# A change to a kernel

A Trainium2 kernel in raw Bass. Each change is traced through the code before it is run; then its result is given, and at the end why.

## The inputs

From the reference program:

~~~python
D_MODEL = 1024
BATCH = 1
SEQ = 512
DEPTH = 1
POOL_WIDTH = D_MODEL // 2
POOL_WINDOWS = (2, 4, 8, 16)
N_POOL_GROUPS = len(POOL_WINDOWS)
POOL_GROUP = POOL_WIDTH // N_POOL_GROUPS
N_HEADS = 8
HEAD_DIM = 64
ATTN_WIDTH = N_HEADS * HEAD_DIM
MOBA_BLOCK = 256
MOBA_TOPK = 3
Q_CHUNK = 32
D_FF = 4 * D_MODEL
N_BRANCHES = 2
IN_WIDTH = POOL_WIDTH + 3 * ATTN_WIDTH + N_BRANCHES * D_MODEL
EPS = 1e-6
NEG = -1e30
CHUNK = 64
D_CONV = D_MODEL
CONV_WIDTH = 31
SSM_EXPAND = 2
D_INNER = SSM_EXPAND * D_MODEL
N_SSM_HEADS = D_INNER // HEAD_DIM
D_STATE = 128
N_GROUPS = 4
SSM_CONV_WIDTH = 4
D_XBC = D_INNER + 2 * N_GROUPS * D_STATE
D_FF_2 = ((8 * D_MODEL // 3 + 255) // 256) * 256
IN_COLS = 2 * D_CONV + D_INNER + D_XBC + N_SSM_HEADS + 2 * D_MODEL
NORM_EPS = 1e-6
LN_EPS = 1e-5
_drawn_inputs = setup_inputs
def setup_inputs(seed=0):
    out = dict(first_inputs(seed))
    for name, value in second_inputs(seed + 1).items():
        if name != "x":
            out[name + "_2"] = value
    return out
def setup_inputs(seed=0):
    import zlib
    import numpy as np
    out = dict(_drawn_inputs(seed))
    spreads = {}
    factors = {'norm_mix_pre': 2.92,
     'b_gate': 8.0,
     'pool_scale': 3.743,
     'norm_mix_post': 3.606,
     'norm_mlp_pre': 4.129,
     'norm_mlp_post': 12.375,
     'b_ada_mix_2': 8.0,
     'norm_mix_w_2': 3.515,
     'conv_dw_b_2': 42.42,
     'conv_ln_w_2': 24.13,
     'conv_ln_b_2': 200.0,
     'ssm_conv_b_2': 59.146,
     'd_skip_2': 200.0,
     'ssm_norm_w_2': 18.254,
     'b_ada_ffn_2': 24.077,
     'norm_ffn_w_2': 8.0}
    for name, (base, spread) in spreads.items():
        noise = np.random.default_rng([zlib.crc32(name.encode()), seed]).standard_normal(out[name].shape)
        drawn = base * np.exp(spread * noise) if base else spread * noise
        out[name] = __import__('jax').numpy.asarray(drawn.astype(out[name].dtype))
    for name, factor in factors.items():
        out[name] = (out[name] * factor).astype(out[name].dtype)
    return out
~~~

## The kernel

This version passes the check below. Parts that the changes do not touch are left out, as marked.

~~~python
from contextlib import ExitStack
import numpy as np
import concourse.bass as bass
from concourse import mybir
F32 = mybir.dt.float32
F32R = mybir.dt.float32r
ACT = mybir.ActivationFunctionType
ALU = mybir.AluOpType
AX = mybir.AxisListType
P = 128
S = 512
D = 1024
KC = D // P
# ... lines 14 to 16 left out
QT = S // P
PANEL = 16 * P
MASKED = 1e33
LOW_PIECES = 4
# ... lines 21 to 23 left out
CONV_TAPS = 31
# ... lines 25 to 36 left out
P_WOUT = P_BRANCH + 4
P_MLP = P_WOUT + 4
# ... lines 39 to 50 left out
T_WOUT = T_BRANCH + 16
T_MLP = T_WOUT + 8
# ... lines 53 to 59 left out
T_FFN = T_WOUT2 + 8
# ... lines 61 to 77 left out
def build(nc, x_in, w_in, cols_in, poolw_in, ada_in, c_in, out):
# ... lines 79 to 84 left out
    with ExitStack() as ctx:
# ... lines 86 to 89 left out
        gemm_bank = [ctx.enter_context(nc.psum_tensor(f"gemm_bank{b}", [P, S], F32)) for b in range(4)]
        aux = [ctx.enter_context(nc.psum_tensor(f"aux_bank{b}", [P, S], F32)) for b in range(4)]
        raw = [sb(f"w_raw{s}", [P, PANEL]) for s in range(2)]
        whi = [sb(f"w_hi{s}", [P, PANEL], F32R) for s in range(2)]
        wlo = [sb(f"w_lo{s}", [P, PANEL], F32R) for s in range(2)]
        h = sb("h", [P, KC, S])
        a_hi = sb("a_hi", [P, KC, S], F32R)
        a_raw = sb("a_raw", [P, KC, S])
        a_lo = nc.alloc_sbuf_tensor_at("a_lo", [P, KC, S], F32R, offset=nc.sbuf_base - KC * S * 4)
        CHUNK = S * 4
        b_at = nc.sbuf_base
        scratch = sb("scratch", [P, 16, S])
        b_hi = nc.alloc_sbuf_tensor_at("b_hi", [P, KC, S], F32R, offset=b_at)
        b_lo = nc.alloc_sbuf_tensor_at("b_lo", [P, KC, S], F32R, offset=b_at + KC * CHUNK)
        b_raw = scratch[:, KC:2 * KC, :]
        arena_at = nc.sbuf_base
        arena = sb("arena", [P, 32, S])
# ... lines 107 to 139 left out
        sq_acc = acc31[:, 0, :]
# ... lines 141 to 157 left out
        shift_row = arena[0:2, 28, 0:2 * P]
# ... lines 159 to 180 left out
        y_sq = [sq[:, 0, :], sq[:, 1, :], tmp[:, 0, :], tmp[:, 1, :]]
        r_row = acc31[:, 1, :]
        cross = acc31[:, 1, :]
        cross_sum = row_b[:, 1, :]
        gained_sq = [tmp[:, 0, :], tmp[:, 1, :]]
        gained_sum = acc31[:, 0, :]
# ... lines 187 to 193 stand in the diff
        ident = sb("ident", [P, P])
        ones = sb("ones", [P, P])
        eps = sb("eps", [P, 2])
        table_out = sb("table_out", [P, 8])
        slopes = sb("slopes", [P, HEADS])
        recip_count = sb("recip_count", [P, 16])
# ... lines 200 to 205 left out
        w_hi_ready = sem("w_hi_ready")
        w_lo_ready = sem("w_lo_ready")
        tile_done = sem("tile_done")
        bank_free = [sem(f"bank_free{b}") for b in range(4)]
# ... lines 210 to 220 left out
        sq_ready = sem("sq_ready")
        sum_done = sem("sum_done")
# ... lines 223 to 229 left out
        a_hi_ready = sem("a_hi_ready")
        a_lo_ready = sem("a_lo_ready")
        b_hi_ready = sem("b_hi_ready")
        b_lo_ready = sem("b_lo_ready")
# ... lines 234 to 250 left out
        relu_ready = sem("relu_ready")
# ... lines 252 to 280 left out
        sq_total = sem("sq_total")
# ... lines 282 to 347 left out
        NEW_ORDER = (0, 1, 2, 4, 6, 3, 5, 7)
# ... lines 349 to 358 left out
        def _(sp):
# ... lines 360 to 368 left out
            with sp.Fori(1, P_END // 2) as i:
                for s in range(2):
                    sp.wait_ge(w_lo_ready, 2 * i + s - 1)
                    sp.dma_start(raw[s][:, :], w_in[bass.ds(2 * i + s, 1)].rearrange("a p n -> (a p) n")) \
                        .then_inc(w_loaded[s], 16)
            if P_END % 2:
                sp.wait_ge(w_lo_ready, P_END - 2)
                sp.dma_start(raw[0][:, :], w_in[P_END - 1]).then_inc(w_loaded[0], 16)
            parts = [(0, k, k + 2) for k in (0, 2, 4, 6)] + [(1, 0, 2), (1, 2, 4), (1, 4, 6), (1, 6, 7), (1, 7, 8)]
            for n, first, end in parts:
                sp.wait_ge(out_raw, KC * n + end)
                sp.dma_start(out[:, first:end, HALF[n]], a_raw[:, first:end, HALF[n]]).then_inc(out_done, 16)
            sp.wait_ge(out_done, 16 * len(parts))
        @block.gpsimd
        def _(pool):
            pool.memset(ones[:, :], 1.0).then_inc(const_step, 1)
            pool.wait_ge(const_step, 1)
            pool.affine_select(out=ident[:, :], in_=ones[:, :], compare_op=ALU.is_equal, fill=0.0, base=0,
# ... lines 387 to 394 left out
            pool.affine_select(out=causal[:, :], in_=ones[:, :], compare_op=ALU.is_ge, fill=0.0, base=0,
                               pattern=[[1, P]], channel_multiplier=-1).then_inc(consts, 1)
            def low_parts(i, s, pieces=range(LOW_PIECES)):
                if 0 in pieces:
                    pool.wait_ge(w_loaded[s], 16 * i + 16)
                    pool.wait_ge(w_hi_ready, 2 * i + s + 1)
                for q in pieces:
                    w = slice(q * PANEL // LOW_PIECES, (q + 1) * PANEL // LOW_PIECES)
                    ins = pool.tensor_tensor(wlo[s][:, w], raw[s][:, w], whi[s][:, w].bitcast(F32), ALU.subtract)
                    if q == LOW_PIECES - 1:
                        ins.then_inc(w_lo_ready, 1)
            def panels_of(at, until):
                with pool.Fori(at, until) as i:
                    low_parts(i, 0)
                    low_parts(i, 1)
# ... lines 410 to 422 stand in the diff
                pool.tensor_tensor(h[:, k, :], h[:, k, :], step3[k % 3], ALU.add).then_inc(h_ready, 1)
            panels_of(P_DT // 2 + 1, P_CONV // 2)
            low_parts(P_CONV // 2, 0)
            for k in range(1, 4):
                pool.wait_ge(sq_ready, SQ_LN + k + 1)
                if k >= 2:
                    pool.wait_ge(ln_low_step, k - 1)
                pool.tensor_tensor(ln_sq[:, 0, :], ln_sq[:, 0, :], ln_sq[:, k, :], ALU.add).then_inc(ln_low_step, 1)
            low_parts(P_CONV // 2, 1)
            panels_of(P_CONV // 2 + 1, P_END // 2)
            if P_END % 2:
                low_parts(P_END // 2, 0)
        @block.tensor
        def _(pe):
            def high_products(bank, slot, blocks, hi, lo, ready=None, of=slice(None)):
                for n, (blk, k) in list(enumerate(blocks))[of]:
                    if ready is not None:
                        pe.wait_ge(ready[0], ready[1] + n)
                    w = slice(blk * P, blk * P + P)
                    pe.matmul(gemm_bank[bank][:, :], whi[slot][:, w], hi[:, k, :], start=(n == 0), stop=False)
                    pe.matmul(gemm_bank[bank][:, :], whi[slot][:, w], lo[:, k, :], start=False, stop=False)
            def low_products(bank, slot, blocks, hi):
                last = len(blocks) - 1
                for n, (blk, k) in enumerate(blocks):
                    mm = pe.matmul(gemm_bank[bank][:, :], wlo[slot][:, blk * P:blk * P + P], hi[:, k, :],
                                   start=False, stop=(n == last))
                mm.then_inc(tile_done, 1)
            def tile_high(i, panel, t, p_it, t_it, blocks, hi, lo, ready=None, first=False, of=slice(None)):
                if first:
                    pe.wait_ge(w_hi_ready, panel + p_it * i + 1)
                pe.wait_ge(bank_free[t % 4], t // 4 + 1 + (t_it // 4) * i)
                high_products(t % 4, panel % 2, blocks, hi, lo, ready, of)
            def tile_low(i, panel, t, p_it, blocks, hi, first=False):
                if first:
                    pe.wait_ge(w_lo_ready, panel + p_it * i + 1)
                low_products(t % 4, panel % 2, blocks, hi)
            def tile(i, panel, t, p_it, t_it, blocks, hi, lo, ready=None, first=False):
                tile_high(i, panel, t, p_it, t_it, blocks, hi, lo, ready, first)
                tile_low(i, panel, t, p_it, blocks, hi, first)
            def tile_pair(tiles, hi, lo, hi_ready, lo_ready, low_weights_first):
                for n in range(len(tiles[0][5])):
                    pe.wait_ge(hi_ready[0], hi_ready[1] + n)
                    for i, panel, t, p_it, t_it, blocks in tiles:
                        blk, k = blocks[n]
                        w = slice(blk * P, blk * P + P)
                        if n == 0:
                            pe.wait_ge(w_hi_ready, panel + p_it * i + 1)
                            pe.wait_ge(bank_free[t % 4], t // 4 + 1 + (t_it // 4) * i)
                        pe.matmul(gemm_bank[t % 4][:, :], whi[panel % 2][:, w], hi[:, k, :], start=(n == 0), stop=False)
                        if low_weights_first:
                            if n == 0:
                                pe.wait_ge(w_lo_ready, panel + p_it * i + 1)
                            pe.matmul(gemm_bank[t % 4][:, :], wlo[panel % 2][:, w], hi[:, k, :], start=False, stop=False)
                if not low_weights_first:
                    for i, panel, t, p_it, t_it, blocks in tiles:
                        pe.wait_ge(w_lo_ready, panel + p_it * i + 1)
                        for blk, k in blocks:
                            pe.matmul(gemm_bank[t % 4][:, :], wlo[panel % 2][:, blk * P:blk * P + P], hi[:, k, :],
                                      start=False, stop=False)
                last = len(tiles[0][5]) - 1
                for n in range(last + 1):
                    pe.wait_ge(lo_ready[0], lo_ready[1] + n)
                    for i, panel, t, p_it, t_it, blocks in tiles:
                        blk, k = blocks[n]
                        mm = pe.matmul(gemm_bank[t % 4][:, :], whi[panel % 2][:, blk * P:blk * P + P], lo[:, k, :],
                                       start=False, stop=(n == last))
                        if n == last:
                            mm.then_inc(tile_done, 1)
            def wide(j):
                return [(2 * k + j % 2, k) for k in range(KC)]
            def spread(n):
                pe.wait_ge(rinv_ready, n + 1)
                for j in range(QT):
                    mm = pe.matmul(aux[1][:, j * P:(j + 1) * P], rinv[:, j:j + 1].to_broadcast([P, P]), ident[:, :],
                                   start=True, stop=True)
                mm.then_inc(r_ready, 1)
# ... lines 499 to 502 left out
            def first_pair():
# ... lines 504 to 507 left out
                def highs(n):
                    if n < FIRST_PIECES - 1:
                        pe.wait_ge(w_part_ready, n + 1)
                    else:
                        pe.wait_ge(w_hi_ready, 1)
                    for k in chunks(n):
                        pe.wait_ge(a_hi_ready, k + 1)
# ... lines 515 to 517 left out
                def lows(n):
                    for k in chunks(n):
                        pe.wait_ge(a_lo_ready, k + 1)
                        for t in range(2):
                            pe.matmul(gemm_bank[t][:, :], whi[0][:, block(k, t)], a_lo[:, k, :], start=False, stop=False)
                def low_weights(n):
                    last = n == FIRST_PIECES - 1
                    if last:
                        pe.wait_ge(w_lo_ready, 1)
                    else:
                        pe.wait_ge(w_low_part, n + 1)
                    for t in range(2):
# ... lines 530 to 532 left out
                        if last:
                            mm.then_inc(tile_done, 1)
# ... lines 535 to 540 left out
            def first_sums():
# ... lines 542 to 545 left out
                mm.then_inc(sum_done, 1)
            def pair_of_heads(i, first):
# ... lines 548 to 582 left out
                def values():
                    pe.wait_ge(t_read, 9 * i + 9)
                    pe.wait_ge(b_lo_ready, i + 1)
# ... lines 586 to 646 left out
            with pe.Fori(0, 2) as i:
                tile_pair([(i, P_WOUT, T_WOUT + j, 2, 4, wide(j)) for j in range(2)], a_hi, a_lo,
                          (a_hi_ready, KC + 1), (a_lo_ready, KC + 1), True)
                for j in range(2, 4):
                    tile(i, P_WOUT + j // 2, T_WOUT + j, 2, 4, wide(j), a_hi, a_lo, first=j % 2 == 0)
# ... lines 652 to 654 left out
            def sums_of_sum(steps, squares_made=None):
# ... lines 656 to 660 left out
                for n, of in enumerate(parts):
                    for j in range(QT):
                        mm = pe.matmul(aux[0][:, j:j + 1], of[:, j * P:(j + 1) * P], ones[:, 0:1],
                                       start=(n == 0 and j == 0), stop=(n == len(parts) - 1 and j == QT - 1),
                                       skip_group_check=True)
                mm.then_inc(sum_done, 1)
            def keep_products(bank, count):
                for _ in range(count):
                    pe.matmul(aux[bank][:, :], whi[P_MLP % 2][:, 0:P], whi[P_MLP % 2][:, 0:S], start=True, stop=True)
            pe.wait_ge(w_hi_ready, P_MLP + 1)
            keep_products(1, 6)
            sums_of_sum(9)
            keep_products(1, 3)
            spread(1)
            for j in range(QT):
# ... lines 676 to 696 stand in the diff
                for j in range(2, 8):
                    tile(i, P_MLP + 4 + j // 2, T_MLP + 8 + j, 8, 16, wide(j), b_hi, b_lo, first=j % 2 == 0)
            def sums_of_parts():
                pe.wait_ge(sq_sum_step, 17)
                pe.wait_ge(gained_step, KC - 2)
                pe.wait_ge(cross_step, 2 * (KC - 2) + 1)
                for n, of in ((0, sq_sum), (1, gained_sum), (2, cross_sum)):
                    for j in range(QT):
                        mm = pe.matmul(aux[0][:, 3 * j + n:3 * j + n + 1], of[:, j * P:(j + 1) * P], ones[:, 0:1],
                                       start=(n == 0 and j == 0), stop=False, skip_group_check=True)
                mm.then_inc(early_sums, 1)
            def sums_of_last():
                pe.wait_ge(cross_step, 2 * (KC - 2) + 2)
                for j in range(QT):
                    pe.matmul(aux[0][:, 3 * j + 2:3 * j + 3], cross[:, j * P:(j + 1) * P], ones[:, 0:1],
                              start=False, stop=False, skip_group_check=True)
                pe.wait_ge(ysq_ready, 16)
                for j in range(QT):
                    mm = pe.matmul(aux[0][:, 3 * j:3 * j + 2], sq[:, 1, j * P:(j + 1) * P], one_gain2[:, :],
                                   start=False, stop=(j == QT - 1), skip_group_check=True)
                mm.then_inc(sum_done, 2)
            mlp(0, True)
            with pe.Fori(1, MLP_GROUPS) as i:
                mlp(i, False)
# ... lines 721 to 723 left out
            spread(3)
# ... lines 725 to 730 left out
            def first_three():
                three = [(P_DT, T_DT, 0), (P_GRP, T_GRP, 0), (P_GRP, T_GRP + 1, 1)]
                for k in range(KC):
                    pe.wait_ge(a_hi_ready, 3 * KC + k + 1)
                    for panel, t, j in three:
                        w = slice((2 * k + j) * P, (2 * k + j + 1) * P)
                        if k == 0:
                            pe.wait_ge(w_hi_ready, panel + 1)
                            pe.wait_ge(bank_free[t % 4], t // 4 + 1)
                        pe.matmul(gemm_bank[t % 4][:, :], whi[panel % 2][:, w], a_hi[:, k, :], start=(k == 0), stop=False)
                        if k == 0:
                            pe.wait_ge(w_lo_ready, panel + 1)
                        pe.matmul(gemm_bank[t % 4][:, :], wlo[panel % 2][:, w], a_hi[:, k, :], start=False, stop=False)
                for tiles in (three[:1], three[1:]):
                    for k in range(KC):
                        pe.wait_ge(a_lo_ready, 3 * KC + k + 1)
                        for panel, t, j in tiles:
# ... lines 748 to 750 left out
                            if k == KC - 1:
                                mm.then_inc(tile_done, 1)
# ... lines 753 to 872 left out
            def token_sums(parts, signal):
                for n, of in enumerate(parts):
                    for j in range(QT):
                        mm = pe.matmul(aux[0][:, j:j + 1], of[:, j * P:(j + 1) * P], ones[:, 0:1],
                                       start=(n == 0 and j == 0), stop=(n == len(parts) - 1 and j == QT - 1),
                                       skip_group_check=True)
# ... lines 879 to 882 left out
            pe.matmul(aux[1][:, :], ones[:, :], u_sum, start=True, stop=True).then_inc(mean_spread, 1)
# ... lines 884 to 944 left out
            def first_ffn_pair():
                slot = P_FFN % 2
                for k in range(KC):
                    pe.wait_ge(a_hi_ready, A_USE_FFN + k + 1)
                    for t in (T_FFN, T_FFN + 1):
                        w = slice((2 * k + t - T_FFN) * P, (2 * k + t - T_FFN + 1) * P)
                        if k == 0:
                            pe.wait_ge(w_hi_ready, P_FFN + 1)
                            pe.wait_ge(bank_free[t % 4], t // 4 + 1)
                        pe.matmul(gemm_bank[t % 4][:, :], whi[slot][:, w], a_hi[:, k, :], start=(k == 0), stop=False)
                        if k == 0:
                            pe.wait_ge(w_lo_ready, P_FFN + 1)
                        pe.matmul(gemm_bank[t % 4][:, :], wlo[slot][:, w], a_hi[:, k, :], start=False, stop=False)
                    if k == 4:
# ... lines 959 to 962 left out
                        mm.then_inc(sum_done, 1)
# ... lines 964 to 971 left out
                for k in range(KC):
                    pe.wait_ge(a_lo_ready, A_USE_FFN + k + 1)
                    for t in (T_FFN, T_FFN + 1):
# ... lines 975 to 977 left out
                        if k == KC - 1:
                            mm.then_inc(tile_done, 1)
# ... lines 980 to 1015 left out
            def low_half(bank, half):
# ... lines 1017 to 1019 left out
                mm.then_inc(tile_done, 1)
# ... lines 1021 to 1034 left out
            pe.wait_ge(w_hi_ready, p_last + 1)
# ... lines 1036 to 1039 left out
            pe.wait_ge(w_lo_ready, p_last + 1)
# ... lines 1041 to 1043 left out
            last_sums(sq[:, 1, :], (0, 1), True).then_inc(sum_done, 1)
# ... lines 1045 to 1052 left out
            last_sums(sq[:, 1, :], (2, 3), True).then_inc(sum_done, 1)
# ... lines 1054 to 1056 left out
        def _(act):
            def round_weights(i, panel, p_it, tile_t, t_it):
                act.wait_ge(w_loaded[panel % 2], 16 * (panel // 2 + 1) + 16 * (p_it // 2) * i)
                if tile_t:
                    act.wait_ge(tile_done, tile_t + t_it * i)
                act.activation(whi[panel % 2][:, :], raw[panel % 2][:, :], ACT.Copy).then_inc(w_hi_ready, 1)
# ... lines 1063 to 1067 left out
            def roots(n, sem_, value, e=0):
                act.wait_ge(sem_, value)
# ... lines 1070 to 1074 left out
            def first_square(k):
                act.activation(first_sq[:, k, :], h[:, k, :], ACT.Square).then_inc(sq_ready, 1)
# ... lines 1077 to 1079 left out
            for n in range(FIRST_PIECES):
                part = first_piece(n)
                act.wait_ge(w_part_loaded[n] if n < FIRST_PIECES - 1 else w_loaded[0], 16)
                act.activation(whi[0][:, part], raw[0][:, part], ACT.Copy) \
                    .then_inc(w_part_ready if n < FIRST_PIECES - 1 else w_hi_ready, 1)
                for k in (2 * n, 2 * n + 1):
                    act.wait_ge(x_loaded[k], 16)
                    act.activation(a_hi[:, k, :], h[:, k, :], ACT.Identity, scale=col("norm_mix_pre", k)) \
                        .then_inc(a_hi_ready, 1)
# ... lines 1089 to 1093 left out
            with act.Fori(0, PAIRS) as i:
# ... lines 1095 to 1118 left out
                act.activation(chunk(b_hi, i), aux[3][:, :], ACT.Copy).then_inc(b_hi_ready, 1)
# ... lines 1120 to 1122 left out
            for m in range(KC):
# ... lines 1124 to 1126 left out
                act.wait_ge(tile_done, T_BRANCH + m + 1)
                act.activation(y_attn[:, m, :], gemm_bank[m % 4][:, :], ACT.Copy).then_inc(bank_free[m % 4], 1)
                if m % 4 == 3:
                    round_weights(0, P_BRANCH + 2 + m // 4, 0, T_BRANCH + m + 1, 0)
            for g4 in range(4):
                act.wait_ge(einsum_done, g4 + 1)
                act.activation(b_hi[:, 4 + g4, :], aux[g4][:, :], ACT.Identity, scale=col("pool_scale", g4)) \
                    .then_inc(b_hi_ready, 1)
            for m in range(KC):
                act.wait_ge(m_ready, m + 1)
                act.activation(a_hi[:, m, :], a_raw[:, m, :], ACT.Copy).then_inc(a_hi_ready, 1)
                if m % 4 == 3:
                    round_weights(0, P_WOUT + m // 4, 0, T_BRANCH + 8 + m + 1, 0)
# ... lines 1140 to 1143 left out
            for i in range(2):
                for j in range(4):
                    act.wait_ge(tile_done, T_WOUT + 4 * i + j + 1)
                    act.wait_ge(sq_sum_step, 4 * i + max(j, 1))
                    act.activation(sq[:, j % 2, :], gemm_bank[(T_WOUT + j) % 4][:, :], ACT.Square).then_inc(ysq_ready, 1)
                    act.activation(chunk(y, 4 * i + j), gemm_bank[(T_WOUT + j) % 4][:, :], ACT.Identity,
                                   scale=col("norm_mix_post", 4 * i + j)).then_inc(bank_free[(T_WOUT + j) % 4], 1)
                    if 4 * i + j in (1, 3, 5):
                        round_weights(i, P_WOUT + 2 + j // 2, 2, T_WOUT + j + 1, 4)
            roots(1, sum_done, 2)
            round_weights(0, P_MLP + 1, 0, T_MLP, 0)
            act.wait_ge(r_second, 1)
            act.activation(r_row, aux[0][:, :], ACT.Copy).then_inc(r_copied, 1)
            for n, k in enumerate(NEW_ORDER):
# ... lines 1158 to 1166 stand in the diff
                act.wait_ge(ada_used, ADA_PIECES * i + n)
                load_ada(ADA_PIECES * i + n + ADA_SLOTS - 1, (n + ADA_SLOTS - 1) % ADA_SLOTS)
            def mlp(i, first, last):
# ... lines 1170 to 1176 stand in the diff
                    if first and j in (1, 2):
                        load_ada(j + 1, j + 1)
                    if 1 <= n < ADA_PIECES - ADA_DOWN[not first] and not (last and n > ADA_PIECES - ADA_SLOTS):
                        next_ada(i, n)
                    if first and j == 1:
                        round_weights(0, P_MLP + 3, 0, T_MLP + 4, 0)
                    elif j % 2 == 1 and not (first and j == 3):
                        round_weights(i, P_MLP + 2 + j // 2, 8, t + 1, 16)
                for j in range(8):
                    t = T_MLP + 8 + j
                    late = ADA_DOWN[not first]
                    if j <= late and not last:
                        next_ada(i, ADA_PIECES - late + j)
                    if last:
                        act.wait_ge(y_step, 8 * i + j + 1)
                        act.wait_ge(sq_sum_step, 10 + max(j - 1, 0))
                        act.activation(sq[:, j % 2, :], y[:, j, :], ACT.Square).then_inc(ysq_ready, 1)
                        if j < KC - 1:
                            if j >= 3:
                                act.wait_ge(gained_step, j - 2)
                            act.activation(gained_sq[j % 2] if j else gained_part, y[:, j, :], ACT.Square,
                                           scale=col("norm_mlp_post", j)).then_inc(sq_ready, 1)
                    if j % 2 == 1:
                        round_weights(i, P_MLP + 6 + j // 2, 8, t + 1, 16)
            mlp(0, True, False)
            with act.Fori(1, MLP_GROUPS - 1) as i:
                mlp(i, False, False)
            mlp(MLP_GROUPS - 1, False, True)
            act.wait_ge(sum_done, 4)
# ... lines 1206 to 1209 left out
            def operand_shifted(n, shift):
                for k in range(KC):
                    act.wait_ge(pre_raw, KC * (n - 2) + k + 1)
                    act.activation(a_hi[:, k, :], a_raw[:, k, :], ACT.Identity, bias=mod[:, shift + k:shift + k + 1]) \
                        .then_inc(a_hi_ready, 1)
# ... lines 1215 to 1218 left out
            act.wait_ge(tile_done, T_DT + 1)
# ... lines 1220 to 1233 left out
            def ssm_group(i, first, last):
                def grp_round(j):
                    round_weights(i, P_GRP + j // 2 + 2, 8, T_GRP + j + 1, 16)
                def bank_of(j):
                    act.wait_ge(tile_done, T_GRP + 16 * i + j + 1)
# ... lines 1239 to 1356 left out
            for k in range(KC):
                act.wait_ge(centered, k + 1)
                act.activation(ln_sq[:, k, :], conv_u[:, k, :], ACT.Square).then_inc(sq_ready, 1)
# ... lines 1360 to 1364 left out
            def store_gate(j):
                t = T_GATE + j
                act.wait_ge(tile_done, t + 1)
                act.activation(g_ssm[:, j, :], gemm_bank[t % 4][:, :], ACT.Copy).then_inc(bank_free[t % 4], 1)
            def silu_value(k):
                value = b_raw[:, k, :]
                act.wait_ge(b_hi_ready, B_USE_CONV + k + 1)
                act.activation(value, value, ACT.Silu, bias=col("conv_ln_b", k)).then_inc(ln_silu, 1)
            def silu_operand(k):
                act.wait_ge(ln_raw, k + 1)
                act.activation(b_hi[:, k, :], b_raw[:, k, :], ACT.Silu, bias=col("conv_ln_b", k)).then_inc(b_hi_ready, 1)
# ... lines 1376 to 1390 left out
            def group_squares(m):
                for k in range(4 * m, 4 * m + 4):
                    if m and k == 4 * m:
                        act.wait_ge(sq_read, m)
                    act.activation(y_sq[k % 4], y_ssm[:, k, :], ACT.Square).then_inc(sq_ready, 1)
# ... lines 1396 to 1412 left out
            for m in range(2):
                for j in range(2):
                    t = T_GATE2 + 2 * m + j
                    act.wait_ge(tile_done, t + 1)
# ... lines 1417 to 1419 left out
                for k in range(4 * m, 4 * m + 4):
                    act.wait_ge(yop_raw, k + 1)
                    act.activation(b_hi[:, k, :], b_raw[:, k, :], ACT.Copy).then_inc(b_hi_ready, 1)
            for k in range(KC):
                act.wait_ge(yop_raw, KC + k + 1)
                act.activation(a_hi[:, k, :], a_raw[:, k, :], ACT.Copy).then_inc(a_hi_ready, 1)
            for m in range(4):
                for j in range(2):
                    t = T_SSM + 2 * m + j
                    act.wait_ge(tile_done, t + 1)
                    act.activation(ssm_out[:, 2 * m + j, :], gemm_bank[t % 4][:, :], ACT.Copy).then_inc(bank_free[t % 4], 1)
                after(P_SSM + m, T_SSM + 2 * m)
            for m in range(4):
                for k in range(2 * m, 2 * m + 2):
                    act.wait_ge(merged, k + 1)
                    act.activation(b_hi[:, k, :], b_raw[:, k, :], ACT.Copy).then_inc(b_hi_ready, 1)
# ... lines 1436 to 1439 left out
            for k in range(KC):
                act.wait_ge(h_ready, 2 * KC + k + 1)
                act.wait_ge(sq_sum_step, 18 + max(k - 1, 0))
                act.activation(sq[:, k % 2, :], h[:, k, :], ACT.Square).then_inc(ysq_ready, 1)
                act.activation(a_hi[:, k, :], h[:, k, :], ACT.Identity, scale=gain2[:, KC + k:KC + k + 1]) \
                    .then_inc(a_hi_ready, 1)
# ... lines 1446 to 1455 left out
            def ffn_up(grp, i, j, p_it, t_it, n_it):
                p, t = P_FFN + grp * (FC + 8) + j, T_FFN + grp * (2 * FC + 8) + 2 * j
                n = FC * grp + j + n_it * i
                if grp or j:
                    act.wait_ge(tile_done, t + t_it * i + 1)
# ... lines 1461 to 1474 left out
            for grp in range(FFN_GROUPS):
# ... lines 1476 to 1482 left out
                for k in range(KC if grp < FFN_GROUPS - 1 else KC - 1):
                    if grp == FFN_GROUPS - 1:
                        act.wait_ge(h_ready, 4 * KC + k + 1)
                        act.wait_ge(sq_sum_step, 26 + max(k - 1, 0))
                        act.activation(sq[:, k % 2, :], h[:, k, :], ACT.Square).then_inc(ysq_ready, 1)
                    if p0 + k + 2 < P_END:
                        round_weights(0, p0 + k + 2, 0, t0 + k + 1, 0)
            for n, half in enumerate(HALF):
# ... lines 1491 to 1494 left out
                act.activation(sq[:, 1, half], h[:, KC - 1, half], ACT.Square).then_inc(ysq_ready, 1)
                act.wait_ge(sum_done, 8 + n)
# ... lines 1497 to 1499 left out
        def _(dve):
# ... lines 1501 to 1505 left out
            def normed_shifted(n, q, base, part):
# ... lines 1507 to 1512 left out
                for k in range(KC):
                    dve.wait_ge(a_hi_ready, base + k + 1)
                    dve.scalar_tensor_tensor(a_lo[:, k, :], a_raw[:, k, :],
                                             mod[:, 24 * part + k:24 * part + k + 1], a_hi[:, k, :].bitcast(F32),
                                             ALU.add, ALU.subtract).then_inc(a_lo_ready, 1)
            def low_parts(use, gain, chunks=range(KC)):
                for k in chunks:
                    dve.wait_ge(a_hi_ready, use + k + 1)
                    dve.scalar_tensor_tensor(a_lo[:, k, :], h[:, k, :], col(gain, k), a_hi[:, k, :].bitcast(F32),
                                             ALU.mult, ALU.subtract).then_inc(a_lo_ready, 1)
            def root_row(n):
# ... lines 1524 to 1527 left out
                dve.tensor_copy(r_row, aux[1][:, :]).then_inc(r_row_ready, 1)
                dve.wait_ge(r_row_ready, n // 2 + 1)
            for b in range(4):
                dve.sem_inc(bank_free[b], 1)
            dve.sem_inc(b_lo_ready, 1)
# ... lines 1533 to 1538 left out
            for n in range(FIRST_PIECES):
# ... lines 1540 to 1543 left out
                dve.wait_ge(w_hi_ready if last else w_part_ready, 1 if last else n + 1)
                ins = dve.tensor_tensor(wlo[0][:, part], raw[0][:, part], whi[0][:, part].bitcast(F32), ALU.subtract)
                ins.then_inc(w_lo_ready if last else w_low_part, 1)
# ... lines 1547 to 1549 left out
            dve.tensor_tensor(sq_acc, first_sq[:, 6, :], first_sq[:, 7, :], ALU.add).then_inc(added[0], 1)
            for k in range(6):
                dve.wait_ge(sq_ready, k + 1)
                dve.wait_ge(added[0], k + 1)
                dve.tensor_tensor(sq_acc, sq_acc, first_sq[:, k, :], ALU.add).then_inc(added[0], 1)
            dve.sem_inc(sq_ready, 2)
            dve.wait_ge(w_hi_ready, 2)
# ... lines 1557 to 1559 left out
            ins.then_inc(w_lo_ready, 1)
# ... lines 1561 to 1564 left out
            with dve.Fori(0, PAIRS) as i:
                def store(j, dst):
                    dve.wait_ge(tile_done, 8 * i + j + 1)
                    dve.tensor_tensor(dst, gemm_bank[j % 4][:, :], r_row, ALU.mult).then_inc(bank_free[j % 4], 1)
                dve.wait_ge(tile_done, 8 * i + 1)
# ... lines 1570 to 1605 left out
                dve.tensor_tensor(chunk(b_lo, i), aux[3][:, :], chunk(b_hi, i).bitcast(F32), ALU.subtract) \
                    .then_inc(b_lo_ready, 1)
            steps = 0
            dve.wait_ge(bank_free[3], 1 + 2 * PAIRS)
            for g in range(4):
# ... lines 1611 to 1631 left out
                dve.scalar_tensor_tensor(pool_x[:, g, w - 1:S], src[:, w - 1:S], 1.0 / w, pool_x[:, g, w - 1:S],
                                         ALU.mult, ALU.subtract).then_inc(win_ready, 1)
# ... lines 1634 to 1639 left out
            for g in range(4):
                dve.wait_ge(b_hi_ready, 4 + g + 1)
                dve.scalar_tensor_tensor(b_lo[:, 4 + g, :], aux[g][:, :], col("pool_scale", g),
                                         b_hi[:, 4 + g, :].bitcast(F32), ALU.mult, ALU.subtract).then_inc(b_lo_ready, 1)
            gated_attention(KC - 1)
            dve.wait_ge(gate_ready, 2 * KC)
            for m in range(KC):
                bank = gemm_bank[m % 4][:, :]
                dve.wait_ge(tile_done, T_BRANCH + 8 + m + 1)
                dve.tensor_tensor(bank, gates[:, m, :], bank, ALU.mult).then_inc(m_step, 1)
                dve.wait_ge(m_step, KC + m + 1)
                dve.tensor_tensor(a_raw[:, m, :], gates[:, 8 + m, :], bank, ALU.add).then_inc(m_ready, 1)
                dve.wait_ge(m_ready, m + 1)
                dve.sem_inc(bank_free[m % 4], 1)
                for k in range(max(m - 1, 0), m if m < KC - 1 else KC):
                    dve.wait_ge(a_hi_ready, KC + k + 1)
                    dve.tensor_tensor(a_lo[:, k, :], a_raw[:, k, :], a_hi[:, k, :].bitcast(F32), ALU.subtract) \
                        .then_inc(a_lo_ready, 1)
# ... lines 1658 to 1667 left out
            dve.wait_ge(a_lo_ready, 16)
            for n, k in enumerate(NEW_ORDER):
# ... lines 1670 to 1673 left out
                    step = bank
                else:
                    dve.wait_ge(pool_scaled, n - 4)
                    step = pool_step[k]
                dve.tensor_tensor(h[:, k, :], h[:, k, :], step, ALU.add).then_inc(h_ready, 1)
            dve.sem_inc(post_step, 3)
# ... lines 1680 to 1688 stand in the diff
            dve.tensor_tensor(sq_acc, aux[3][:, :], new_sq[0], ALU.add).then_inc(sq_total, 1)
            root_row(2)
            def ada_product(i, n):
                w, m = ada_w[n % ADA_SLOTS], 3 * (n // 2)
                def whole_tile(at, m):
                    return dve.tensor_tensor_reduce(w[:, at:at + D], w[:, at:at + D], c_row, 1.0, 0.0, ALU.mult, ALU.add,
                                                    mod_part[:, m:m + 1])
# ... lines 1696 to 1708 left out
                dve.wait_ge(ada_used, ADA_PIECES * i + ADA_PIECES)
                dve.tensor_tensor(mod[:, bass.ds(12 * i, 12)] if not isinstance(i, int) else mod[:, 12 * i:12 * i + 12],
                                  mod_part[:, :],
                                  cols[:, bass.ds(COLS["b_ada"] + 12 * i, 12)], ALU.add).then_inc(mod_ready, 1)
            def mlp(i, first, last):
                for j in range(8):
# ... lines 1715 to 1729 stand in the diff
                    dve.wait_ge(tile_done, t + 16 * i + 1)
                    if first:
                        dve.tensor_copy(y[:, j, :], bank).then_inc(y_step, 1)
                    else:
                        dve.tensor_tensor(y[:, j, :], y[:, j, :], bank, ALU.add).then_inc(y_step, 1)
                    dve.wait_ge(y_step, 8 * i + j + 1)
                    dve.sem_inc(bank_free[t % 4], 1)
# ... lines 1737 to 1745 left out
                    if last and j < 7:
# ... lines 1747 to 1754 left out
                        if j:
                            dve.wait_ge(sq_ready, 2 * KC + j + 1)
# ... lines 1757 to 1760 left out
                    if last and j == KC - 2:
                        dve.wait_ge(mod_ready, MLP_GROUPS)
                        for part, name in enumerate(("norm_mix_w", "norm_ffn_w")):
                            dve.scalar_tensor_tensor(gain2[:, KC * part:KC * part + KC],
                                                     mod[:, 24 * part + KC:24 * part + 2 * KC], 1.0,
                                                     cols[:, COLS[name]:COLS[name] + KC], ALU.add, ALU.mult) \
# ... lines 1767 to 1774 stand in the diff
            mlp(MLP_GROUPS - 1, False, True)
            def summed(n):
                return aux[0][:, 0:3 * QT].rearrange("p (j n) -> p j n", n=3)[:, :, n]
            def added_part(k):
                if k >= 3:
                    dve.wait_ge(h_ready, KC + k - 2)
                dve.scalar_tensor_tensor(step3[k % 3], y[:, k, :], col("norm_mlp_post", k), aux[1][:, :],
                                         ALU.mult, ALU.mult).then_inc(post_step, 1)
            def new_operand(k):
                dve.wait_ge(h_ready, KC + k + 1)
                dve.scalar_tensor_tensor(a_raw[:, k, :], h[:, k, :], gain2[:, k:k + 1], aux[2][:, :],
# ... lines 1786 to 1809 left out
            for k in range(KC):
                dve.wait_ge(a_hi_ready, 3 * KC + k + 1)
                dve.scalar_tensor_tensor(a_lo[:, k, :], a_raw[:, k, :], mod[:, k:k + 1], a_hi[:, k, :].bitcast(F32),
                                         ALU.add, ALU.subtract).then_inc(a_lo_ready, 1)
# ... lines 1814 to 1835 left out
            def keep_sums():
# ... lines 1837 to 1839 left out
                dve.tensor_tensor(win_t[:, :], aux[2][:, P:2 * P], cum_t[:, :], ALU.subtract).then_inc(last_ready, 1)
                dve.tensor_copy(cum[:, :], aux[3][0:SSM_HEADS, :]).then_inc(cum_step, 1)
            def ssm_group(i, first, last):
                def done(j):
                    dve.wait_ge(tile_done, T_GRP + 16 * i + j + 1)
# ... lines 1845 to 1870 left out
                for q in range(2):
# ... lines 1872 to 1876 left out
                    dve.sem_inc(freed(2 * q), 1)
# ... lines 1878 to 1986 left out
            for k in range(KC + 2):
# ... lines 1988 to 1990 left out
                if k >= 7:
                    dve.wait_ge(sq_ready, SQ_LN + k - 1)
# ... lines 1993 to 2006 left out
            for k in range(KC):
                dve.wait_ge(ln_silu, k + 1)
                dve.tensor_tensor(b_lo[:, k, :], b_raw[:, k, :], b_hi[:, k, :].bitcast(F32),
                                  ALU.subtract).then_inc(b_lo_ready, 1)
            gated_outputs(GROUPS - 1)
            for k in range(KC):
                t = T_CONV + k
                if k % 2 == 0:
                    for n in range(1, 4):
                        dve.wait_ge(sq_ready, 4 * KC + 2 * k + n)
# ... lines 2017 to 2020 left out
                dve.wait_ge(tile_done, t + 1)
# ... lines 2022 to 2025 left out
            def y_operand(first, value, hi, hi_sem, hi_base, lo, lo_sem, spreads):
# ... lines 2027 to 2031 left out
                for k in range(KC):
                    dve.wait_ge(hi_sem, hi_base + k + 1)
                    dve.tensor_tensor(lo[:, k, :], value[:, k, :], hi[:, k, :].bitcast(F32),
                                      ALU.subtract).then_inc(lo_sem, 1)
            dve.wait_ge(ln_silu, KC)
            dve.wait_ge(tile_done, T_GATE2)
            y_operand(8, b_raw, b_hi, b_hi_ready, B_USE_SSM, b_lo, b_lo_ready, 2)
            dve.wait_ge(tile_done, T_SSM)
            dve.wait_ge(b_lo_ready, B_USE_SSM + 1 + KC)
            y_operand(0, a_raw, a_hi, a_hi_ready, A_USE_SSM, a_lo, a_lo_ready, 4)
            for k in range(KC + 1):
                if k < KC:
                    t = T_SSM + 8 + k
                    t1 = T_SSM + k
                    dve.wait_ge(tile_done, t + 1)
# ... lines 2047 to 2053 left out
                if k >= 1:
                    dve.wait_ge(b_hi_ready, B_USE_WOUT + k)
                    dve.tensor_tensor(b_lo[:, k - 1, :], b_raw[:, k - 1, :], b_hi[:, k - 1, :].bitcast(F32),
                                      ALU.subtract).then_inc(b_lo_ready, 1)
            def add_gated(k, t, part, n, done_count):
                dve.wait_ge(tile_done, done_count)
# ... lines 2060 to 2065 left out
                dve.sem_inc(bank_free[t % 4], 1)
# ... lines 2067 to 2071 left out
            def plain_low(k):
                dve.wait_ge(a_hi_ready, A_USE_FFN + k + 1)
                dve.scalar_tensor_tensor(a_lo[:, k, :], h[:, k, :], gain2[:, KC + k:KC + k + 1],
                                         a_hi[:, k, :].bitcast(F32), ALU.mult, ALU.subtract).then_inc(a_lo_ready, 1)
# ... lines 2076 to 2099 left out
            def first_ffn_up():
                gate, value = gemm_bank[T_FFN % 4][:, :], gemm_bank[(T_FFN + 1) % 4][:, :]
# ... lines 2102 to 2213 left out
def columns(v):
# ... lines 2215 to 2224 left out
    wide = v["conv_dw_w_2"].reshape(CONV_TAPS, KC, P).transpose(2, 1, 0)
# ... lines 2226 to 2255 left out
~~~

## The check

Each version is built for the chip and then run in the instruction-level simulator with its race detector on. The run must end, and the outputs must be finite and agree with the reference within bounds. A version can fail by a data race, a semaphore race, a deadlock, NaN or inf, wrong values, a read of memory that it has not written, or a refusal by the build. The simulator fills memory that was never written with NaN and refuses most reads of bytes that still belong to an earlier tile.

## Change 1, to the kernel above

~~~diff
--- before.py
+++ after.py
@@ -187,7 +187,8 @@
         gained_part, cross_part, sq_part = [aux[b][:, :] for b in (1, 2, 3)]
         step3 = [tmp[:, 0, :], tmp[:, 1, :], acc31[:, 0, :]]
         pool_step = {3: arena[:, 20, :], 5: arena[:, 21, :], 7: arena[:, 22, :]}
-        new_sq = [arena[:, 23 + n, :] for n in range(7)] + [arena[:, 20, :]]
+        new_sq = [arena[:, 23 + n, :] for n in range(7)] + [aux[3][:, :]]
+        first_relu = arena[:, 21, :]
         cols = sb("cols", [P, NCOL])
         poolw = sb("poolw", [P, 4, P])
         u_sum = poolw[:, :, :].rearrange("p g n -> p (g n)")
@@ -410,13 +411,14 @@
             pool.wait_ge(w_lo_ready, 2)
             panels_of(1, P_MLP // 2)
             low_parts(P_MLP // 2, 0)
-            low_parts(P_MLP // 2, 1, (0, 1))
+            low_parts(P_MLP // 2, 1, (0,))
             pool.wait_ge(r_copied, 1)
             for k in (3, 5, 7):
                 pool.tensor_tensor(pool_step[k], y[:, k, :], r_row, ALU.mult).then_inc(pool_scaled, 1)
-            low_parts(P_MLP // 2, 1, (2, 3))
             pool.wait_ge(sq_ready, KC + 2)
             pool.tensor_tensor(new_sq[0], new_sq[0], new_sq[1], ALU.add).then_inc(pool_pair, 1)
+            pool.wait_ge(a_lo_ready, 3 * KC)
+            low_parts(P_MLP // 2, 1, (1, 2, 3))
             panels_of(P_MLP // 2 + 1, P_DT // 2 + 1)
             for k in range(KC):
                 pool.wait_ge(post_step, KC + k + 1)
@@ -676,21 +678,51 @@
                 mm = pe.matmul(aux[0][:, j * P:(j + 1) * P], rinv[:, j:j + 1].to_broadcast([P, P]), ident[:, :],
                                start=True, stop=True)
             mm.then_inc(r_second, 1)
+            def first_four():
+                def product(j, k, weights, operand, start=False, stop=False):
+                    w = slice((2 * k + j % 2) * P, (2 * k + j % 2 + 1) * P)
+                    return pe.matmul(gemm_bank[(T_MLP + j) % 4][:, :], weights[(P_MLP + j // 2) % 2][:, w], operand[:, k, :],
+                                     start=start, stop=stop)
+                for n, k in enumerate(NEW_ORDER):
+                    pe.wait_ge(a_hi_ready, 2 * KC + n + 1)
+                    for j in range(4):
+                        if n == 0:
+                            pe.wait_ge(w_hi_ready, P_MLP + j // 2 + 1)
+                            pe.wait_ge(bank_free[(T_MLP + j) % 4], (T_MLP + j) // 4 + 1)
+                        product(j, k, whi, a_hi, start=(n == 0))
+                        if j < 2:
+                            if n == 0:
+                                pe.wait_ge(w_lo_ready, P_MLP + 1)
+                            product(j, k, wlo, a_hi)
+                for n, k in enumerate(NEW_ORDER):
+                    pe.wait_ge(a_lo_ready, 2 * KC + n + 1)
+                    for j in range(2):
+                        mm = product(j, k, whi, a_lo, stop=(n == KC - 1))
+                        if n == KC - 1:
+                            mm.then_inc(tile_done, 1)
+                for k in NEW_ORDER:
+                    product(2, k, whi, a_lo)
+                for k in NEW_ORDER[:KC // 2]:
+                    product(3, k, whi, a_lo)
+                pe.wait_ge(sq_total, 6)
+                for j in range(QT):
+                    mm = pe.matmul(aux[0][:, j:j + 1], sq_acc[:, j * P:(j + 1) * P], ones[:, 0:1],
+                                   start=(j == 0), stop=(j == QT - 1), skip_group_check=True)
+                mm.then_inc(sum_done, 1)
+                for k in NEW_ORDER[KC // 2:]:
+                    product(3, k, whi, a_lo)
+                tile_low(0, P_MLP + 1, T_MLP + 2, 8, wide(2), a_hi, first=True)
+                spread(2)
+                tile_low(0, P_MLP + 1, T_MLP + 3, 8, wide(3), a_hi)
             def mlp(i, first):
-                order = NEW_ORDER if first else range(KC)
-                tile_pair([(i, P_MLP, T_MLP + j, 8, 16, [(2 * k + j, k) for k in order]) for j in range(2)], a_hi, a_lo,
-                          (a_hi_ready, 2 * KC + 1), (a_lo_ready, 2 * KC + 1), True)
-                tile_high(i, P_MLP + 1, T_MLP + 2, 8, 16, wide(2), a_hi, a_lo, first=True)
                 if first:
-                    pe.wait_ge(sq_total, 6)
-                    for j in range(QT):
-                        mm = pe.matmul(aux[0][:, j:j + 1], sq_acc[:, j * P:(j + 1) * P], ones[:, 0:1],
-                                       start=(j == 0), stop=(j == QT - 1), skip_group_check=True)
-                    mm.then_inc(sum_done, 1)
-                tile_low(i, P_MLP + 1, T_MLP + 2, 8, wide(2), a_hi, first=True)
-                if first:
-                    spread(2)
-                for j in range(3, 8):
+                    first_four()
+                else:
+                    tile_pair([(i, P_MLP, T_MLP + j, 8, 16, wide(j)) for j in range(2)], a_hi, a_lo,
+                              (a_hi_ready, 2 * KC + 1), (a_lo_ready, 2 * KC + 1), True)
+                    for j in range(2, 4):
+                        tile(i, P_MLP + 1, T_MLP + j, 8, 16, wide(j), a_hi, a_lo, first=j % 2 == 0)
+                for j in range(4, 8):
                     tile(i, P_MLP + j // 2, T_MLP + j, 8, 16, wide(j), a_hi, a_lo, first=j % 2 == 0)
                 tile_pair([(i, P_MLP + 4, T_MLP + 8 + j, 8, 16, wide(j)) for j in range(2)], b_hi, b_lo,
                           (b_hi_ready, KC + KC * i + 1), (b_lo_ready, 1 + KC + KC * i + 1), False)
@@ -1158,9 +1190,12 @@
                 act.wait_ge(h_ready, n + 1)
                 act.activation(a_hi[:, k, :], h[:, k, :], ACT.Identity, scale=col("norm_mlp_pre", k)) \
                     .then_inc(a_hi_ready, 1)
-                act.activation(new_sq[n], h[:, k, :], ACT.Square).then_inc(sq_ready, 1)
+                if n < 5:
+                    act.activation(new_sq[n], h[:, k, :], ACT.Square).then_inc(sq_ready, 1)
+            for n in (7, 5, 6):
+                act.activation(new_sq[n], h[:, NEW_ORDER[n], :], ACT.Square).then_inc(sq_ready, 1)
+            round_weights(0, P_MLP + 2, 0, T_MLP + 2, 0)
             roots(2, sum_done, 3)
-            round_weights(0, P_MLP + 2, 0, T_MLP + 2, 0)
             load_ada(0, 0)
             load_ada(1, 1)
             def next_ada(i, n):
@@ -1170,7 +1205,7 @@
                 for j in range(8):
                     t = T_MLP + j
                     act.wait_ge(relu_ready, 8 * i + j + 1)
-                    bank = gemm_bank[t % 4][:, :]
+                    bank = first_relu if first and j == 0 else gemm_bank[t % 4][:, :]
                     act.activation(b_hi[:, j, :], bank, ACT.Square).then_inc(b_hi_ready, 1)
                     act.activation(bank, bank, ACT.Square).then_inc(act_step, 1)
                     n = j - ADA_FIRST if first else j
@@ -1680,9 +1715,9 @@
             for n, k in enumerate(NEW_ORDER):
                 low_parts(2 * KC + n - k, "norm_mlp_pre", (k,))
             dve.wait_ge(sq_ready, 2 * KC)
-            dve.tensor_tensor(aux[3][:, :], new_sq[2], new_sq[3], ALU.add).then_inc(sq_total, 1)
-            for n in range(4, KC):
-                dve.wait_ge(sq_total, n - 3)
+            for n in range(2, KC - 1):
+                if n > 2:
+                    dve.wait_ge(sq_total, n - 2)
                 dve.tensor_tensor(aux[3][:, :], aux[3][:, :], new_sq[n], ALU.add).then_inc(sq_total, 1)
             dve.wait_ge(pool_pair, 1)
             dve.wait_ge(sq_total, 5)
@@ -1715,15 +1750,20 @@
                     t = T_MLP + j
                     dve.wait_ge(tile_done, t + 16 * i + 1)
                     bank = gemm_bank[t % 4][:, :]
-                    dve.scalar_tensor_tensor(bank, bank, 0.0, r_row, ALU.max, ALU.mult).then_inc(relu_ready, 1)
+                    value = first_relu if first and j == 0 else bank
+                    dve.scalar_tensor_tensor(value, bank, 0.0, r_row, ALU.max, ALU.mult).then_inc(relu_ready, 1)
+                    if first and j == 0:
+                        dve.wait_ge(relu_ready, 1)
+                        dve.sem_inc(bank_free[t % 4], 1)
                     n = j - ADA_FIRST if first else j
                     if 0 <= n < ADA_PIECES - ADA_DOWN[not first]:
                         ada_product(i, n)
                     dve.wait_ge(act_step, 8 * i + j + 1)
-                    dve.tensor_tensor(b_lo[:, j, :], bank, b_hi[:, j, :].bitcast(F32), ALU.subtract) \
+                    dve.tensor_tensor(b_lo[:, j, :], value, b_hi[:, j, :].bitcast(F32), ALU.subtract) \
                         .then_inc(b_lo_ready, 1)
-                    dve.wait_ge(b_lo_ready, 1 + KC + KC * i + j + 1)
-                    dve.sem_inc(bank_free[t % 4], 1)
+                    if not (first and j == 0):
+                        dve.wait_ge(b_lo_ready, 1 + KC + KC * i + j + 1)
+                        dve.sem_inc(bank_free[t % 4], 1)
                 for j in range(8):
                     t = T_MLP + 8 + j
                     bank = gemm_bank[t % 4][:, :]
@@ -1767,8 +1807,8 @@
                                 .then_inc(gain2_ready, 1)
             dve.wait_ge(c_ready, 1)
             dve.wait_ge(params_loaded, 16)
+            mlp(0, True, False)
             dve.tensor_tensor(one_gain2[:, 1:2], col("norm_mlp_post", KC - 1), col("norm_mlp_post", KC - 1), ALU.mult)
-            mlp(0, True, False)
             with dve.Fori(1, MLP_GROUPS - 1) as i:
                 mlp(i, False, False)
             dve.memset(sq_part, 0.0).then_inc(sq_sum_step, 1)
~~~

### Trace

1. Hunks in order.
 - Names: `new_sq[7]` moves from arena chunk 20 to PSUM `aux[3]`; `first_relu` is arena chunk 21, the bytes of `pool_step[5]`.
 - Pool: only piece 0 of panel P_MLP+1 comes before the `r_copied` wait; pieces 1 to 3 follow a new wait on `a_lo_ready` 3*KC.
 - PE: `first_four` replaces the first group's tiles 0 to 3 (gemm banks 0 to 3); `mlp` keeps the old form for i >= 1.
 - ACT: squares 7, 5, 6 go after the `a_hi` loop; `round_weights(P_MLP+2)` goes before `roots(2, ...)`; tile 0's squares read and write `first_relu`.
 - DVE: the sum starts from `aux[3]`; tile 0 writes `first_relu` and frees its bank early; the `one_gain2` product moves after `mlp(0)`.

2. Sum of squares. ACT makes n = 0..4, then 7, 5, 6: eight `sq_ready` increments on top of 8 (six squares and `dve.sem_inc(sq_ready, 2)`). DVE waits for 16, then adds n = 2, 3, 4, 5, 6 to `aux[3]`: `sq_total` goes 1 to 5, with waits 1 to 4 between. It waits `sq_total` 5 and `pool_pair` 1, and adds `new_sq[0]`, by then 0+1. All eight squares enter once and `sq_total` ends at 6, PE's wait. Pool's wait at KC+2 = 10 means n = 0 and 1, which remain first.

3. Is ACT's write to `aux[3]` ordered? Square 7 follows `act.wait_ge(h_ready, 8)` in the last loop trip, so every h add, and any step held in a PSUM bank, is complete. The earlier einsum readers of `aux[3]` fed `b_lo`, PE, `tile_done` and the h path. PE touches only aux 0 and 1 here; DVE returns to `aux[3]` after `sq_ready` 16. The write is fp32 to PSUM, legal for ScalarE; each DVE add has one PSUM input. Closed.

4. Pool. Piece 0 performs the `w_loaded` and `w_hi_ready` waits, so pieces 1 to 3 need none. Piece 3 still increments `w_lo_ready`, once. Can `a_lo_ready` 24 deadlock? The count is 8 + 8 + 8; the last eight need `a_hi_ready` 17 to 24, which need `h_ready` 1 to 8, which need `pool_scaled` up to 3, given before this wait. DVE makes these low parts before its `sq_ready` and `pool_pair` waits. No cycle.

5. `first_four`, high pass. The block is 2k + j%2, equal to `wide(j)`; slot (P_MLP + j//2) % 2. At n = 0, j = 0 needs `w_hi_ready` P_MLP+1 and `w_lo_ready` P_MLP+1; neither waits on later PE work. j = 2 needs `w_hi_ready` P_MLP+2, given by `round_weights(0, P_MLP + 1, 0, T_MLP, 0)` before ACT's h loop. The four banks wait for their release by the WOUT tiles T_WOUT+4..7. At n = 7, k = 7 all have eight high products.

6. Low pass. Tiles 0 and 1 take `a_lo` by `a_lo_ready` 17..24; each last product increments `tile_done`, to T_MLP+1 and T_MLP+2. Tile 2 takes eight k, tile 3 four, then four after the sums. `tile_low` adds `wlo` for both with stops and increments to T_MLP+3 and +4. Every tile has hi*hi, hi*lo and lo*hi once. The sums go to `aux[0]`, so their `start` does not clear has_written bits of a gemm bank: the Trainium skill's PSUM page limits that clear to the output's bank and quadrants.

7. Cycle around ACT's moved rounding? ACT waits `tile_done` T_MLP+2 and panel P_MLP+2's load. The load waits `w_lo_ready` P_MLP+1, done. T_MLP+2 needs `a_hi`, `a_lo` and the weights and bank releases of step 5, none of which waits on this ACT instruction. ACT then reaches roots, waiting `sum_done` 3; PE needs `sq_total` 6, which needs squares ACT has already issued. PE then waits `w_lo_ready` P_MLP+2, which Pool gives after `a_lo_ready` 24, then `rinv_ready` 3. No cycle.

8. Overwritten weights? Rounding P_MLP+2 replaces the slot of P_MLP. Its last `whi` and `wlo` products belong to tiles 0 and 1 and precede T_MLP+2; the skill's TensorE page says matmuls complete in program order. Tiles 2 and 3 read the other slot, reloaded only after `tile_done` T_MLP+4 (`round_weights(0, P_MLP + 3, 0, T_MLP + 4, 0)`). Closed.

9. Is any gemm bank a scratch for the h steps? PE now opens banks 2 and 3 at `a_hi_ready` 17, while DVE may be on steps n = 1..4. The lines that define `bank` for n < 5 are left out. Had it meant gemm banks 2 or 3, this would collide; the printed lines do not show that, and no printed `bank_free` signal follows those steps. Open, unproved.

10. `first_relu`. Tile 0: DVE writes chunk 21 from bank 0 and `r_row`; `relu_ready` 1 releases ACT, which writes `b_hi[0]` and squares the chunk in place, `act_step` 1; DVE then subtracts. The chunk is written before it is read, all under one name. Its older contents, `pool_step[5]`, were read by the h add whose `h_ready` leads through `a_hi` to `tile_done`. The value in `b_lo` is unchanged in meaning.

11. Early `bank_free`: DVE waits `relu_ready` 1, so its read of bank 0 is complete, and no later tile-0 instruction uses the bank. Still one increment for tile 0; tile 4 writes afterwards. The dropped `b_lo_ready` wait only guarded that release; tile 1 waits for the higher count 1+KC+2.

12. Could the adaptive-weight loads land on chunk 21? `load_ada(0, 0)` and `load_ada(1, 1)` are issued after roots 2. The placement of `ada_w` is left out. Slots 2 and 3 load after `relu_ready` 2 and 3, when tile 0's subtraction has completed on DVE's FIFO. For slots 0 and 1 an overlap cannot be excluded from printed lines, nor is one shown.

13. `r_row` and tile order. DVE's `root_row(2)` precedes `mlp`; `spread(2)` sits before tile 3's low weights and waits nothing from tile 0's evacuation. DVE takes tile 0 once `r_row` is new; PE needs bank 0 again only at tile 4. No cycle.

14. `one_gain2`: its reader on PE comes after `ysq_ready` 16 and `cross_step` in the last group, past DVE instructions that follow the moved product. The `params_loaded` wait stays ahead of it. For i >= 1 `tile` on P_MLP+1 with j = 2, 3 gives the old waits; `a_hi_ready` there is already past.

15. Weighing. Counts, accumulation groups, weight slots and bank releases all close. The riskiest new access is ACT's square into `aux[3]`, closed by `act.wait_ge(h_ready, n + 1)` at n = 7. Two placements stay unseen, the h-step banks and `ada_w`; either could make a data race. The forecast is a pass.

Verdict before the run: it passes the check (chance of passing: 77 in 100).

### Result

The version passed the check. It also gave the right result on a Trainium2 chip.

## Why change 1 passed

A near version read memory that it had not written, or went out of bounds:

~~~text
RuntimeError: Attempt to read data for sbuf tensor a_lo_49 (id: 15) accessed memory that's potentially conflicting with
  - a_raw (line 87, 
~~~

From that version to this one:

~~~diff
--- before.py
+++ after.py
@@ -189,5 +189,5 @@
         pool_step = {3: arena[:, 20, :], 5: arena[:, 21, :], 7: arena[:, 22, :]}
         new_sq = [arena[:, 23 + n, :] for n in range(7)] + [aux[3][:, :]]
-        first_relu = a_raw[:, 0, :]
+        first_relu = arena[:, 21, :]
         cols = sb("cols", [P, NCOL])
         poolw = sb("poolw", [P, 4, P])
~~~

The place most easily broken is the new home for tile 0's relu. `a_lo` is placed at `offset=nc.sbuf_base - KC * S * 4` right after `a_raw`, so both names cover the same 16384 bytes per partition. `a_raw[:, 0, :]` is therefore `a_lo[:, 0, :]`.

That chunk is still live when DVE takes tile 0. After `first_four`, tiles 4 to 7 of the first group still read all of `a_lo` through `tile`. Later groups read all of `a_lo` again through `tile_pair` and `tile`. A relu written there would destroy the low part for every later group, on any schedule.

The near version did this, and its message names a read of `a_lo` against `a_raw`; the reader is likely one of these PE matmuls. The line that keeps this version right is `first_relu = arena[:, 21, :]`. Those bytes last held `pool_step[5]`. Its h add raises `h_ready`, which leads through `a_hi_ready` to the `tile_done` that DVE awaits before writing. DVE, ACT and DVE then use the chunk under one name, ordered by `relu_ready` and `act_step`. The rule of shared bytes comes from the code and the message.

The trace in hindsight. The forecast was right. Step 10 decided it: it traces the old reader of chunk 21 and the write, in-place square and subtraction of tile 0. It names who held the bytes before, but not that `a_lo` stays live past tile 0, which is why the chunk had to lie outside `a_raw`. Steps 9 and 12 rested on left-out lines: the banks of the early h steps and the placement of `ada_w`. The pass, with the race detector on, shows no conflict in either. Step 15 ranked the `aux[3]` square as riskiest; it is sound by `h_ready` 8, but the near version shows that the relu's storage was the more fragile choice.

To carry over. When an intermediate moves to borrowed SBUF so that a bank can be freed early, list every name placed on those bytes, including manual offsets, and check that no reader of any of them, in this pass or later loop trips, comes after the new write and before those bytes are written anew under the reader's own name.
